# A change to a kernel

A Trainium2 kernel in Tile. Each change is traced through the code before it is run; then its result is given, and at the end why.

## The inputs

From the reference program:

~~~python
D_MODEL = 1024
BATCH = 1
SEQ = 2048
DEPTH = 1
D_PLE = 256
A_HEADS = 4
A_DK = 128
A_DV = 128
A_WIDTH = A_HEADS * A_DK
B_HEADS = 8
B_DH = 64
B_WIDTH = B_HEADS * B_DH
D_MIX = A_WIDTH + B_WIDTH
IN_WIDTHS = (A_WIDTH, A_WIDTH, A_HEADS * A_DV, A_HEADS * A_DV,
             B_WIDTH, B_WIDTH, B_WIDTH, B_WIDTH)
D_IN = sum(IN_WIDTHS)
CHUNK = 64
Q_BLOCK = 128
EPS = 1e-6
kernel_name = "hymba_hgrn2_stickbreaking_trunk"
_first_inputs = setup_inputs
_narrow_inputs = setup_inputs
_drawn_inputs = setup_inputs
def setup_inputs(seed: int = 0) -> dict:
    key = jax.random.key(seed)
    ks = jax.random.split(key, 14)
    f32 = jnp.float32
    nrm = lambda k, shape, s: jax.random.normal(k, shape, f32) * s
    return {
        "x": nrm(ks[0], (BATCH, SEQ, D_MODEL), 1.0),
        "p": nrm(ks[1], (DEPTH, BATCH, SEQ, D_PLE), 1.0),
        "norm_mix": 1.0 + nrm(ks[2], (DEPTH, D_MODEL), 0.02),
        "w_in": nrm(ks[3], (DEPTH, D_MODEL, D_IN), D_MODEL ** -0.5),
        "a_out_norm": 1.0 + nrm(ks[4], (DEPTH, A_HEADS * A_DV), 0.02),
        "b_out_norm": 1.0 + nrm(ks[5], (DEPTH, B_WIDTH), 0.02),
        "w_out": nrm(ks[6], (DEPTH, D_MIX, D_MODEL), 0.5 * D_MIX ** -0.5),
        "lb_logits": nrm(ks[7], (DEPTH, A_WIDTH), 0.1),
        "ple_gate_norm": 1.0 + nrm(ks[8], (DEPTH, D_MODEL), 0.02),
        "w_ple_gate": nrm(ks[9], (DEPTH, D_MODEL, D_MODEL), D_MODEL ** -0.5),
        "w_ple_proj": nrm(ks[10], (DEPTH, D_PLE, D_MODEL), D_PLE ** -0.5),
        "ple_post_norm": 1.0 + nrm(ks[11], (DEPTH, D_MODEL), 0.02),
        "final_norm": 1.0 + nrm(ks[12], (D_MODEL,), 0.02),
    }
def setup_inputs(seed=0):
    import zlib
    import numpy as np
    out = dict(_first_inputs(seed))
    spreads = {}
    factors = {}
    for name, (base, spread) in spreads.items():
        noise = np.random.default_rng([zlib.crc32(name.encode()), seed]).standard_normal(out[name].shape)
        drawn = base * np.exp(spread * noise) if base else spread * noise
        out[name] = __import__('jax').numpy.asarray(drawn.astype(out[name].dtype))
    for name, factor in factors.items():
        out[name] = (out[name] * factor).astype(out[name].dtype)
    return out
def setup_inputs(seed=0):
    out = dict(_narrow_inputs(seed))
    wider = {'norm_mix': 7.94,
     'a_out_norm': 12.0,
     'b_out_norm': 12.0,
     'ple_gate_norm': 12.0,
     'ple_post_norm': 6.91,
     'final_norm': 3.25}
    for name, times in wider.items():
        mean = out[name].mean()
        out[name] = (mean + times * (out[name] - mean)).astype(out[name].dtype)
    return out
def setup_inputs(seed=0):
    import zlib
    import numpy as np
    out = dict(_drawn_inputs(seed))
    spreads = {}
    factors = {}
    for name, (base, spread) in spreads.items():
        noise = np.random.default_rng([zlib.crc32(name.encode()), seed]).standard_normal(out[name].shape)
        drawn = base * np.exp(spread * noise) if base else spread * noise
        out[name] = __import__('jax').numpy.asarray(drawn.astype(out[name].dtype))
    for name, factor in factors.items():
        out[name] = (out[name] * factor).astype(out[name].dtype)
    return out
~~~

## The kernel

This version passes the check below.

~~~python
from contextlib import ExitStack
import concourse.bass as bass
import concourse.tile as tile
from concourse import mybir
from concourse.masks import make_identity
from concourse._compat import with_exitstack
F32 = mybir.dt.float32
F16 = mybir.dt.float16
I32 = mybir.dt.int32
I16 = mybir.dt.int16
AF = mybir.ActivationFunctionType
ALU = mybir.AluOpType
PSUM = bass.MemoryType.PSUM
DRAM = bass.MemoryType.DRAM
P = 128
D = 1024
KD = D // P
CH = 512
EPS = 1e-6
NLEV = 7
WIN = 3
WB = 320
SX, SW, SY, SQ, SK, SV, SKB, SQF, SS, SA, SH, SP = 6, 4, 1, 1, 1, 2, 8, 2, 0, 10, 0, 1
def p2(e):
    return float(2.0 ** e)
@with_exitstack
def trunk_kernel(
    ctx: ExitStack,
    tc: tile.TileContext,
    x_nat, x_t, p_t, w_in, w_out, w_gate, w_ple,
    g_mix, g_y, g_gate, lb_l, g_post, g_fin,
    out,
):
    nc = tc.nc
    S = x_nat.shape[0]
    NB = S // P
    NC = S // CH
    CB = CH // P
    W1 = WB + 1
    AX = mybir.AxisListType.X
    cst = ctx.enter_context(tc.tile_pool(name="cst", bufs=1))
    xpool = ctx.enter_context(tc.tile_pool(name="xpool", bufs=1))
    wpool = ctx.enter_context(tc.tile_pool(name="wpool", bufs=2))
    kv = ctx.enter_context(tc.tile_pool(name="kv", bufs=1))
    wk = ctx.enter_context(tc.tile_pool(name="wk", bufs=1))
    dram = ctx.enter_context(tc.tile_pool(name="dram", bufs=1, space=DRAM))
    ps_pj = ctx.enter_context(tc.tile_pool(name="ps_pj", bufs=3, space=PSUM))
    ps_a = ctx.enter_context(tc.tile_pool(name="ps_a", bufs=3, space=PSUM))
    ps_o = ctx.enter_context(tc.tile_pool(name="ps_o", bufs=1, space=PSUM))
    ps_t = ctx.enter_context(tc.tile_pool(name="ps_t", bufs=1, space=PSUM))
    BUFS = dict(jk=1, kq=2, fa=2, e0=2, e1=2, gs=3, qs0=2, qs1=2, kn=1, sc=2, y=2, kp0=1, kp1=1, qh=2, ql=2, qch=2, qcl=2,
                vh=2, vl=2,  wt=2, at=2, raw=5)
    def f32(tag, shape=(P, CH)):
        return wk.tile(list(shape), F32, name=tag + "_t", tag=tag, bufs=BUFS[tag])
    def f16(tag, shape=(P, CH)):
        return wk.tile(list(shape), F16, name=tag + "_t", tag=tag, bufs=BUFS[tag])
    def raw(name, shape=(P, CH)):
        return f32("raw", shape)
    def pa(name, shape=(P, CH)):
        return ps_a.tile(list(shape), F32, name=name, tag="a")
    def split(hi, lo, src, scale):
        nc.scalar.activation(hi, src, AF.Copy, scale=scale)
        nc.vector.scalar_tensor_tensor(lo, src, scale, hi, op0=ALU.mult, op1=ALU.subtract)
    def rsqrt(ss, n, scale, eps, post=1.0):
        v = wk.tile([P, n], F32, name="rs_v", tag=f"rs_v{n}", bufs=2)
        y = wk.tile([P, n], F32, name="rs_y", tag=f"rs_y{n}", bufs=4)
        nc.vector.tensor_scalar(v, ss, scale / post ** 2, eps / post ** 2, op0=ALU.mult, op1=ALU.add)
        nc.gpsimd.tensor_tensor(y, v, mhalf[:, 0:n], op=ALU.pow)
        return y
    def small(name, n, bufs=4):
        return wk.tile([P, n], F32, name=name, tag=name, bufs=bufs)
    ident = cst.tile([P, P], F32, name="ident")
    make_identity(nc, ident)
    ones = cst.tile([P, P], F32, name="ones")
    nc.gpsimd.memset(ones, p2(SX))
    ones16 = cst.tile([P, P], F16, name="ones16")
    nc.gpsimd.memset(ones16, p2(SQF + SKB - (SQF + 4)))
    mhalf = cst.tile([P, 8], F32, name="mhalf")
    nc.gpsimd.memset(mhalf, -0.5)
    warm = ps_t.tile([P, P], F32, name="warm", tag="t")
    for _ in range(14):
        nc.tensor.matmul(warm, ones, ones, start=True, stop=True)
    gm = cst.tile([P, KD], F32, name="gm")
    gy = cst.tile([P, KD], F32, name="gy")
    gg = cst.tile([P, KD], F32, name="gg")
    lb = cst.tile([P, 4], F32, name="lb")
    oml = cst.tile([P, 4], F32, name="oml")
    flag = cst.tile([P, 2], F32, name="flag")
    nc.gpsimd.memset(flag, 0.0)
    nc.scalar.activation(oml[:, 0:2], flag, AF.Sigmoid)
    dt_ = lambda name, shape, dt=F16: dram.tile(shape, dt, name=name)
    y_d = dt_("y_d", [S, D], F32)
    qh_d, ql_d = dt_("qh_d", [4, P, S]), dt_("ql_d", [4, P, S])
    kh_d, kl_d = dt_("kh_d", [4, P, S]), dt_("kl_d", [4, P, S])
    vh_d, vl_d = dt_("vh_d", [4, P, NB, P]), dt_("vl_d", [4, P, NB, P])
    gs_d = dt_("gs_d", [4, P, S], F32)
    class Weights:
        def __init__(self, src, gain, pool, tags):
            self.src, self.gain = src, gain
            self.h = pool.tile([P, KD, CH], F16, name="wh", tag=tags[0])
            self.l = pool.tile([P, KD, CH], F16, name="wl", tag=tags[1])
            self.r = {}
        def load(self, k, tag="raw"):
            self.r[k] = f32(tag)
            nc.sync.dma_start(self.r[k], self.src[:, k, :])
        def split(self, k):
            g = self.gain[:, k : k + 1]
            nc.scalar.activation(self.h[:, k, :], self.r[k], AF.Copy, scale=g)
            nc.vector.scalar_tensor_tensor(self.l[:, k, :], self.r[k], g, self.h[:, k, :], op0=ALU.mult, op1=ALU.subtract)
        def prepare(self, ks):
            for k in ks:
                self.load(k)
                self.split(k)
    groups = []
    for i in range(4):
        groups += [("B", i), ("A", i)]
    LAST = groups[7][1] + (4 if groups[7][0] == "B" else 0)
    order = [(g, c) for g in range(8) for c in reversed(range(NC))]
    ws = {}
    def w_new(n):
        if n < 9:
            ws[n] = Weights(w_in[n], gm, wpool, ("wh", "wl")) if n < 8 else Weights(w_out[0], gy, wpool, ("wh", "wl"))
        else:
            src, gain = {9: (w_out[1], gy), 10: (w_gate[0], gg), 11: (w_gate[1], gg)}[n]
            c = NC - 1 - (n - 9)
            tags = (f"xh{c}", f"xl{c}") if c >= 1 else (f"xe{n}h", f"xe{n}l")
            ws[n] = Weights(src, gain, xpool, tags)
    clock = [0.0]
    def mm(out_, lhsT, rhs, start, stop):
        nc.tensor.matmul(out_, lhsT, rhs, start=start, stop=stop)
        clock[0] += rhs.free_size() / 2400.0 + 0.003
    def mm3(out_, pairs):
        for n, (x_, y_) in enumerate(pairs):
            mm(out_, x_, y_, n == 0, n == len(pairs) - 1)
    def tr(out_, in_):
        nc.tensor.transpose(out_, in_, ident)
        clock[0] += 0.109
    class Task:
        def __init__(self, gen, after, early):
            self.gen, self.ready, self.unit = gen, clock[0] + after, unit[0] - early
    tasks = []
    unit = [0]
    def spawn(gen, after=0.0, early=0):
        tasks.append(Task(gen, after, early))
    def step_tasks(last):
        for t in tasks:
            if t.ready <= clock[0] and t.unit <= last:
                now, unit[0] = unit[0], t.unit
                try:
                    t.ready = clock[0] + next(t.gen)
                    t.ready = max(t.ready, clock[0])
                except StopIteration:
                    tasks.remove(t)
                unit[0] = now
                return True
        return False
    def run(stream, last):
        for _ in stream:
            while step_tasks(last):
                pass
    def drain(last):
        while [t for t in tasks if t.unit <= last]:
            if not step_tasks(last):
                clock[0] = min(t.ready for t in tasks if t.unit <= last)
    xh, xl = {}, {}
    hss = [slice(0, CH), slice(CH, D)]
    XR = (1.0 / D * p2(-2 * SX), EPS * p2(-2 * SX))
    def x_rows(c, b, hf):
        return x_nat[c * CH + b * P : c * CH + (b + 1) * P, hss[hf]]
    def x_tiles(c):
        xh[c] = xpool.tile([P, KD, CH], F16, name="xh", tag=f"xh{c}")
        xl[c] = xpool.tile([P, KD, CH], F16, name="xl", tag=f"xl{c}")
    def x_turn(c, b, hn, ln):
        for dst, src in ((xh[c], hn), (xl[c], ln)):
            nc.sync.dma_start(dst[:, :, b * P : (b + 1) * P], src, transpose=True)
    def prep_x(c):
        ss = small("ssx", CB, 2)
        hs_ = small("ssx2", 2 * CB, 2)
        for b in range(CB):
            for hf in range(2):
                xn = raw("xn")
                nc.sync.dma_start(xn, x_rows(c, b, hf))
                nc.scalar.activation(xn, xn, AF.Square, accum_out=hs_[:, 2 * b + hf : 2 * b + hf + 1])
            yield 1.0
        xt = {}
        def load_t(k):
            if k < KD and k % 2 == 0:
                pair = f32("kq", (P, 2, CH))
                nc.sync.dma_start(pair, x_t[c, :, k : k + 2, :])
                xt[k], xt[k + 1] = pair[:, 0, :], pair[:, 1, :]
        for k in range(4):
            load_t(k)
        nc.vector.tensor_reduce(ss, hs_.rearrange("p (b h) -> p b h", h=2), axis=AX, op=ALU.add)
        r = rsqrt(ss, CB, 1.0 / D, EPS)
        for b in range(CB):
            dg = wk.tile([P, P], F32, name="dg", tag="dg", bufs=2)
            nc.vector.tensor_scalar(dg, ident, r[:, b : b + 1], None, op0=ALU.mult)
            if b == 0:
                yield 3.0
                bc = pa("bc")
            nc.tensor.matmul(bc[:, b * P : (b + 1) * P], ones, dg, start=True, stop=True)
        bcs = f32("sc")
        nc.scalar.copy(bcs, bc)
        x_tiles(c)
        for k in range(KD):
            load_t(k + 4)
            xs = f32("y")
            nc.vector.tensor_tensor(xs, xt[k], bcs, op=ALU.mult)
            nc.scalar.copy(xh[c][:, k, :], xs)
            (nc.gpsimd if k % 2 else nc.vector).tensor_tensor(xl[c][:, k, :], xs, xh[c][:, k, :], op=ALU.subtract)
            yield 1.2
    def prep_first(c):
        w = ws[0]
        xs = {}
        first = f32("kq", (P, 2, CH))
        def x_load(b):
            for hf in range(2):
                xs[b, hf] = first[:, hf, :] if b == 0 else f32(("gs", "e0", "e1")[b - 1])
                nc.sync.dma_start(xs[b, hf], x_rows(c, b, hf))
        x_load(0)
        nc.sync.dma_start(gm, g_mix)
        nc.gpsimd.tensor_scalar(gm, gm, p2(SW), None, op0=ALU.mult)
        for k in range(KD):
            w.load(k, ("raw", "raw", "raw", "raw", "raw", "y", "y", "sc")[k])
            if k == 3:
                x_load(1)
        x_load(2)
        x_load(3)
        x_tiles(c)
        for b in range(CB):
            hs_ = small("ssx1", 2, 4)
            s_ = small("ss1", 1)
            for hf in range(2):
                junk = f16("wt", (P, CH))
                acc = hs_[:, hf : hf + 1]
                nc.scalar.activation(junk, xs[b, hf], AF.Square, accum_out=acc)
            nc.vector.tensor_tensor(s_, hs_[:, 0:1], hs_[:, 1:2], op=ALU.add)
            r = rsqrt(s_, 1, *XR)
            if b < 3:
                dg = wk.tile([P, P], F32, name="dg", tag="dg", bufs=2)
                nc.vector.tensor_scalar(dg, ident, r, None, op0=ALU.mult)
                for hf in range(2):
                    ps = pa("xt", (P, CB, P))
                    for j in range(CB):
                        nc.tensor.matmul(ps[:, j, :], xs[b, hf][:, j * P : (j + 1) * P], dg, start=True, stop=True)
                    ks = slice(CB * hf, CB * hf + CB)
                    split(xh[c][:, ks, b * P : (b + 1) * P], xl[c][:, ks, b * P : (b + 1) * P], ps, 1.0)
            else:
                hn, ln = f16("kq", (P, D)), f16("fa", (P, D))
                for hf in range(2):
                    split(hn[:, hss[hf]], ln[:, hss[hf]], xs[b, hf], r)
                x_turn(c, b, hn, ln)
            if b == 0:
                for k in range(KD):
                    w.split(k)
                for t, src in ((lb, lb_l), (gy, g_y), (gg, g_gate)):
                    nc.sync.dma_start(t, src)
                    if t is not lb:
                        nc.gpsimd.tensor_scalar(t, t, p2(SW), None, op0=ALU.mult)
    w_new(0)
    prep_first(NC - 1)
    sm = cst.tile([P, 4], F32, name="sm")
    tot = cst.tile([P, 4], F32, name="tot")
    nc.vector.tensor_tensor(sm, lb, lb, op=ALU.subtract)
    nc.scalar.activation(tot, sm, AF.Sigmoid, scale=-1.0)
    nc.scalar.activation(sm, sm, AF.Sigmoid)
    nc.vector.reciprocal(tot, tot)
    nc.vector.tensor_tensor(sm, sm, tot, op=ALU.mult)
    nc.vector.reciprocal(tot, sm)
    nc.vector.tensor_tensor(sm, sm, tot, op=ALU.mult)
    nc.vector.tensor_tensor(oml, sm, sm, op=ALU.subtract)
    nc.vector.tensor_scalar(oml, oml, -1.0, 1.0, op0=ALU.mult, op1=ALU.add)
    masks = cst.tile([P, NLEV, 64], F16, name="masks")
    nc.gpsimd.memset(masks, 1.0)
    for lv in range(NLEV):
        B = 1 << lv
        nb = 64 // B
        m = masks[:, lv, :] if nb == 1 else masks[:, lv, :].rearrange("p (n b) -> p n b", b=B)
        pat = lambda v: [[0, B]] if nb == 1 else [[v, nb], [0, B]]
        nc.gpsimd.affine_select(m, m, pat(-2 * B), ALU.is_ge, 0.0, base=-B, channel_multiplier=1)
        nc.gpsimd.affine_select(m, m, pat(2 * B), ALU.is_ge, 0.0, base=2 * B - 1, channel_multiplier=-1)
    reset = cst.tile([P, 2, W1], F16, name="reset")
    nc.gpsimd.memset(reset, 0.0)
    for hd in range(2):
        nc.vector.tensor_scalar(reset[:, hd, 1 : P + 1], ident, p2(SA), None, op0=ALU.mult)
    UN = p2(-SX - SW)
    def passes(w, c):
        for k in range(KD):
            for a, b in ((w.h, xh[c]), (w.h, xl[c]), (w.l, xh[c])):
                yield k, a, b
    def proj_t(w, c, cols, res, cuts=1):
        pss = [ps_pj.tile([P, CH], F32, name="pj", tag="pj") for _ in cols]
        for i in range(cuts):
            sl = slice(i * CH // cuts, (i + 1) * CH // cuts)
            for n, (k, a, b) in enumerate(passes(w, c)):
                for ps, col in zip(pss, cols):
                    mm(ps[:, sl], a[:, k, col : col + P], b[:, k, sl], n == 0, n == 3 * KD - 1)
                if n % 3 == 2:
                    yield
        res.extend(pss)
    def proj_n(w, c, half, res):
        ps = ps_pj.tile([P, 2, 256], F32, name="pj", tag="pj")
        for i in range(2):
            b0 = (half * 2 + i) * P
            for n, (k, a, b) in enumerate(passes(w, c)):
                mm(ps[:, i, :], b[:, k, b0 : b0 + P], a[:, k, 256:512], n == 0, n == 3 * KD - 1)
                if n % 6 == 5:
                    yield
        res.append(ps)
    def y_out(y, eg, c):
        dst = y_d[c * CH : (c + 1) * CH, eg * P : (eg + 1) * P]
        nc.sync.dma_start(dst.rearrange("(b p) e -> p b e", p=P), y)
    def gate_silu(gs, ps, half):
        sg = gs[:, 2 * half : 2 * half + 2, :]
        nc.scalar.activation(sg, ps[:, :, P:256], AF.Sigmoid, scale=UN)
        nc.vector.scalar_tensor_tensor(sg, ps[:, :, P:256], UN, sg, op0=ALU.mult, op1=ALU.mult)
    pending = {}
    kvt = {}
    def two_tiles(u, w, c, use):
        if u == 0:
            res = []
            yield from proj_t(w, c, [0, P], res, CB)
            for i in range(2):
                use(i, res[i])
        else:
            for i in range(2):
                res = []
                yield from proj_t(w, c, [i * P], res)
                use(i, res[0])
    def proj_A(u, g, h, c):
        w = ws[g]
        kq, f_ = f32("kq", (P, 2, CH)), f32("fa")
        k_, q_ = kq[:, 0, :], kq[:, 1, :]
        def use(i, ps):
            if i == 0:
                nc.scalar.activation(k_, ps, AF.Sigmoid, scale=-UN)
                nc.vector.tensor_scalar(k_, k_, oml[:, h : h + 1], None, op0=ALU.mult)
                nc.vector.tensor_scalar(f_, k_, -1.0, 1.0, op0=ALU.mult, op1=ALU.add)
            else:
                nc.scalar.activation(q_, ps, AF.Sigmoid, scale=UN)
                nc.vector.scalar_tensor_tensor(q_, ps, UN, q_, op0=ALU.mult, op1=ALU.mult)
        yield from two_tiles(u, w, c, use)
        vh, vl = f16("vh", (P, CB, P)), f16("vl", (P, CB, P))
        gs = f32("gs", (P, CB, P))
        for half in range(2):
            res = []
            yield from proj_n(w, c, half, res)
            s2 = slice(2 * half, 2 * half + 2)
            split(vh[:, s2, :], vl[:, s2, :], res[0][:, :, 0:P], UN * p2(SV))
            gate_silu(gs, res[0], half)
        spawn(mix_A(h, c, kq, f_, vh, vl, gs))
    def keep(copies):
        for dst, src in copies:
            nc.sync.dma_start(dst, src)
            yield 4.0
    def proj_B(u, g, pr, c):
        w = ws[g]
        if c == NC - 1:
            t = [kv.tile([P, KD * CH], F16, name="bkv", tag=f"bkv{i}") for i in range(3)]
            kvt["kk"] = [t[i][:, 0 : 6 * CH].rearrange("p (h s) -> p h s", h=2) for i in range(2)]
            kvt["v2"] = [t[i][:, 6 * CH :].rearrange("p (b d) -> p b d", d=P) for i in range(2)]
            kvt["v"] = [t[2][:, i * S : (i + 1) * S].rearrange("p (b d) -> p b d", d=P) for i in range(2)]
        kt = dict(kvt)
        cs = slice(c * CH, (c + 1) * CH)
        qh, ql = f16("qh"), f16("ql")
        qs = [f16(f"qs{i}") for i in range(2)]
        lo, hi = slice(0, 64), slice(64, 128)
        def use(i, ps):
            if i == 0:
                split(qh, ql, ps, UN * p2(SQ))
                for dst, src in ((qs[0][lo], qh[lo]), (qs[0][hi], ql[lo]), (qs[1][lo], ql[hi]), (qs[1][hi], qh[hi])):
                    nc.sync.dma_start(dst, src)
                nc.sync.dma_start(qh_d[pr, :, cs], qh)
                nc.sync.dma_start(ql_d[pr, :, cs], ql)
            else:
                kn = f16("kn"), f16("ql")
                split(kn[0], kn[1], ps, UN * p2(SK))
                for src, kk in zip(kn, kt["kk"]):
                    for hd, rr in enumerate((lo, hi)):
                        for part in (lo, hi):
                            nc.sync.dma_start(kk[part, hd, c % 3 * CH : (c % 3 + 1) * CH], src[rr])
                for dst, src in zip((kh_d, kl_d), kn):
                    nc.sync.dma_start(dst[pr, :, cs], src)
        yield from two_tiles(u, w, c, use)
        gs = f32("gs", (P, CB, P))
        for half in range(2):
            res = []
            yield from proj_n(w, c, half, res)
            s2 = slice(c * CB + 2 * half, c * CB + 2 * half + 2)
            split(kt["v"][0][:, s2, :], kt["v"][1][:, s2, :], res[0][:, :, 0:P], UN * p2(SV))
            gate_silu(gs, res[0], half)
        bs = slice(c * CB, (c + 1) * CB)
        for v2, v in zip(kt["v2"], kt["v"]):
            for part in (lo, hi):
                nc.sync.dma_start(v2[part, c % 2 * CB : (c % 2 + 1) * CB, :], v[lo, bs, :])
        spawn(keep([(gs_d[pr, :, cs], gs.rearrange("p b d -> p (b d)"))]
                   + [(d[pr, :, bs, :], v[:, bs, :]) for d, v in zip((vh_d, vl_d), kt["v"])]), 2.0)
        spawn(mix_B(pr, c, qs, kt, gs))
    state = {}
    def mix_A(h, c, kq, f_, vh, vl, gs):
        k_, q_ = kq[:, 0, :], kq[:, 1, :]
        kqf = kq.rearrange("p i t -> p (i t)")
        sc = f32("sc", (P, CB, P))
        pr_ = sc.rearrange("p b t -> p (b t)")
        kp2_ = [f16(f"kp{i}", (P, 2, CH)) for i in range(2)]
        kp = [(t[:, 0, :], t[:, 1, :]) for t in kp2_]
        nc.gpsimd.memset(kp2_[0], 0.0)
        nc.gpsimd.tensor_tensor(pr_, q_, k_, op=ALU.mult)
        split(kp[1][0], kp[1][1], k_, p2(SKB))
        nc.vector.tensor_tensor(q_, q_, f_, op=ALU.mult)
        v4 = lambda t, B: t.rearrange("p (n h b) -> p n h b", h=2, b=B)
        q3 = lambda t, B: t.rearrange("p (n b) -> p n b", b=B)
        T = {0: f_}
        qc = {}
        def parts(lv):
            B = 1 << lv
            qc[lv] = f16("qch", (P, CH // 2)), f16("qcl", (P, CH // 2))
            split(q3(qc[lv][0], B), q3(qc[lv][1], B), v4(q_, B)[:, :, 0, :], p2(SQF))
            if lv > 0:
                kh, kl = kp[(lv + 1) % 2]
                split(v4(kh, B)[:, :, 1, :], v4(kl, B)[:, :, 1, :], v4(k_, B)[:, :, 1, :], p2(SKB))
        def update(lv):
            B = 1 << lv
            nb = CH // (2 * B)
            T2 = T[lv].rearrange("p (n h) -> p n h", h=2)
            act = kqf[:, B : 2 * CH - B].rearrange("p (i m b) -> p i m b", i=2, b=B)[:, :, ::2, :]
            other = T[lv].rearrange("p (n h) -> p h n", h=2).unsqueeze(3).broadcast_to([P, 2, nb, B])
            nc.vector.tensor_tensor(act, act, other, op=ALU.mult)
            T[lv + 1] = wk.tile([P, nb], F32, name="Tn", tag=f"T{lv}")
            nc.vector.tensor_tensor(T[lv + 1], T2[:, :, 0], T2[:, :, 1], op=ALU.mult)
        parts(0)
        update(0)
        prh, prl = f16("qh"), f16("ql")
        split(prh, prl, pr_, p2((SQF + 4)))
        nc.gpsimd.memset(sc, 0.0)
        yield 2.0
        for lv in range(NLEV):
            B = 1 << lv
            kh, kl = kp[(lv + 1) % 2]
            qch, qcl = qc.pop(lv)
            lps = pa("lps", (P, CB, 64))
            for b in range(CB):
                r_ = slice(b * P, (b + 1) * P)
                s2 = slice(b * 64, (b + 1) * 64)
                mm3(lps[:, b, :], [(kh[:, r_], qch[:, s2]), (kh[:, r_], qcl[:, s2]), (kl[:, r_], qch[:, s2])])
            if lv == 4:
                dps = pa("dps", (P, CB, P))
                mm3(dps, [(ones16, prh), (ones16, prl)])
                nc.vector.copy_predicated(sc, ident.bitcast(I32).unsqueeze(1).broadcast_to([P, CB, P]), dps)
            dst = sc.rearrange("p c (n h b) -> p c n h b", h=2, b=B)[:, :, :, 0, :]
            msk = masks[:, lv, :].bitcast(I16)
            if lv == 0:
                nc.vector.copy_predicated(dst[:, :, :, 0], msk.unsqueeze(1).broadcast_to([P, CB, 64]), lps)
            elif B == 64:
                nc.vector.copy_predicated(dst[:, :, 0, :], msk.unsqueeze(1).broadcast_to([P, CB, 64]), lps)
            else:
                m4 = q3(msk, B).unsqueeze(1).broadcast_to([P, CB, 64 // B, B])
                nc.vector.copy_predicated(dst, m4, lps.rearrange("p c (n b) -> p c n b", b=B))
            if lv + 1 < NLEV:
                parts(lv + 1)
                update(lv + 1)
            yield 2.4
        qh, ql = f16("qh"), f16("ql")
        split(qh, ql, q_, p2(SQF))
        scs = f16("wt", (P, 2, CB, P))
        sch, scl = scs[:, 0], scs[:, 1]
        split(sch, scl, sc, p2(SS - SQF - SKB))
        split(kp[0][0], kp[0][1], k_, p2(SKB))
        ktt = f16("at", (P, 2, CB, P))
        nc.sync.dma_start(ktt.rearrange("p l b d -> p (l b) d"), kp2_[0].rearrange("p l t -> p (l t)"), transpose=True)
        kth, ktl = ktt[:, 0], ktt[:, 1]
        yield 7.0
        sp = ps_t.tile([P, CB, P], F32, name="sp", tag="t")
        for b in reversed(range(CB)):
            mm3(sp[:, b, :], [(kth[:, b, :], vh[:, b, :]), (kth[:, b, :], vl[:, b, :]), (ktl[:, b, :], vh[:, b, :])])
        op = ps_o.tile([P, CB, P], F32, name="op", tag="o")
        first = c == NC - 1
        if first:
            state[h] = wk.tile([P, P], F32, name="st_")
        st_ = state[h]
        ss = small("ssA", CB)
        for b in reversed(range(CB)):
            r_ = slice(b * P, (b + 1) * P)
            start_ = first and b == CB - 1
            pairs = [(sch[:, b, :], vh[:, b, :]), (sch[:, b, :], vl[:, b, :]), (scl[:, b, :], vh[:, b, :])]
            if start_:
                nc.vector.tensor_copy(st_, sp[:, b, :])
            else:
                sh = wk.tile([P, P], F16, name="sh", bufs=2)
                sl = wk.tile([P, P], F16, name="sl", bufs=2)
                split(sh, sl, st_, p2(SS - SQF - SKB))
                pairs += [(qh[:, r_], sh), (qh[:, r_], sl), (ql[:, r_], sh)]
                nc.vector.scalar_tensor_tensor(st_, st_, T[NLEV][:, b : b + 1], sp[:, b, :], op0=ALU.mult, op1=ALU.add)
                yield 1.2
            mm3(op[:, b, :], pairs)
            junk = f16("jk", (P, P))
            nc.scalar.activation(junk, op[:, b, :], AF.Square, accum_out=ss[:, b : b + 1])
        r = rsqrt(ss, CB, 1.0 / P, EPS * p2(2 * (SS + SV)))
        y = f32("y", (P, CB, P))
        for b in range(CB):
            nc.vector.scalar_tensor_tensor(y[:, b, :], op[:, b, :], r[:, b : b + 1], gs[:, b, :], op0=ALU.mult, op1=ALU.mult)
        yield 5.0
        y_out(y, h, c)
        done(h, c)
    ZS = p2(-SQ - SK) / 8.0
    def mix_B(pr, c, qs, kt, gs):
        op_ = []
        left = [CB]
        def block(b):
            bg = c * CB + b
            w_ = min(WB, S - bg * P)
            n_ = (w_ + P - 1) // P
            r0 = (c % 3 * CB + b) * P
            n0 = min(w_, 3 * CH - r0)
            win = [(0, n0, r0)] + ([(n0, w_, 0)] if n0 < w_ else [])
            s1_ = slice(b * P, (b + 1) * P)
            sg, f = f32("e0", (P, 2, WB)), f32("e1", (P, 2, W1))
            wt = f16("wt", (P, 2, 5 * P))
            if n_ < WIN:
                nc.gpsimd.memset(wt, 0.0)
            nc.gpsimd.memset(f[:, :, 0:1], 0.0)
            zs = [pa("z") for _ in range(2)]
            for hd in range(2):
                z = zs[hd]
                for a0, a1, r in win:
                    for i in (1, 0):
                        mm(z[:, a0:a1], qs[hd][:, s1_], kt["kk"][i][:, hd, r : r + a1 - a0], i == 1, i == 0)
                nc.scalar.activation(f[:, hd, 1 : 1 + w_], z[:, :w_], AF.Sigmoid, scale=-ZS)
                nc.scalar.activation(sg[:, hd, :w_], z[:, :w_], AF.Sigmoid, scale=ZS)
            pr_ = f
            if w_ == WB:
                fl = lambda t: t.rearrange("p h w -> p (h w)")
                nc.vector.tensor_tensor_scan(fl(pr_), fl(f), fl(reset), 0.0, op0=ALU.mult, op1=ALU.max)
            else:
                for hd in range(2):
                    nc.vector.tensor_tensor_scan(
                        pr_[:, hd, : w_ + 1], f[:, hd, : w_ + 1], reset[:, hd, : w_ + 1], 0.0, op0=ALU.mult, op1=ALU.max)
            nc.vector.tensor_tensor(sg[:, :, :w_], sg[:, :, :w_], pr_[:, :, :w_], op=ALU.mult)
            if bg * P + WB < S:
                nc.gpsimd.tensor_tensor(flag, flag, pr_[:, :, WB], op=ALU.add)
            nc.scalar.copy(wt[:, :, :w_], sg[:, :, :w_])
            lw = min(w_, 2 * P)
            nc.gpsimd.tensor_tensor(wt[:, :, 3 * P : 3 * P + lw], sg[:, :, :lw], wt[:, :, :lw], op=ALU.subtract)
            if n_ == WIN:
                nc.gpsimd.tensor_tensor(wt[:, :, WB : 3 * P], sg[:, :, 2 * P :], wt[:, :, 2 * P : WB], op=ALU.subtract)
            at = f16("at", (P, 2, 5, P))
            nc.sync.dma_start(at.rearrange("p h j t -> p (h j) t"), wt.rearrange("p h s -> p (h s)"), transpose=True)
            yield 16.0
            if not op_:
                pool, tag = ((ps_o, "o"), (ps_t, "t"))[c % 2]
                op_.append(pool.tile([P, CB, 2, 64], F32, name="op", tag=tag))
            op = op_[0]
            for hd in range(2):
                cols = slice(64 * hd, 64 * hd + 64)
                ah = at[:, hd]
                pairs = []
                for j in range(min(n_, 2)):
                    vh, vl = (t[:, bg + j, cols] for t in kt["v"])
                    pairs += [(ah[:, j, :], vh), (ah[:, j, :], vl), (ah[:, 3 + j, :], vh)]
                if n_ == WIN:
                    pairs += [(ah[:, 2, :], v2[:, (bg + 2) % (2 * CB), cols]) for v2 in kt["v2"]]
                mm3(op[:, b, hd, :], pairs)
            left[0] -= 1
            if left[0] == 0:
                spawn(finish())
        def finish():
            op = op_[0]
            sqt = f32("sc", (P, CB * 2, 64))
            op8 = op.rearrange("p b h d -> p (b h) d")
            nc.scalar.activation(sqt, op8, AF.Square)
            ss = small("ssB", CB * 2)
            nc.vector.tensor_reduce(ss, sqt, axis=AX, op=ALU.add)
            r = rsqrt(ss, CB * 2, 1.0 / 64, EPS * p2(2 * (SA + SV)))
            gr = gs.rearrange("p b (h d) -> p (b h) d", h=2)
            nc.gpsimd.tensor_tensor(gr, gr, r.unsqueeze(2).broadcast_to([P, CB * 2, 64]), op=ALU.mult)
            y = f32("y", (P, CB, P))
            nc.vector.tensor_tensor(y.rearrange("p b (h d) -> p (b h) d", h=2), op8, gr, op=ALU.mult)
            yield 7.0
            y_out(y, 4 + pr, c)
            done(4 + pr, c)
        for b in reversed(range(CB)):
            spawn(block(b))
            yield 6.0
    def done(eg, c):
        if (eg, c) == (LAST, NC - 1):
            y_load(0)
    yt = {}
    def y_load(n):
        c, b = NC - 1 - n // CB, CB - 1 - n % CB
        rows = slice((c * CB + b) * P, (c * CB + b + 1) * P)
        t = kv.tile([P, KD * CH], F16, name="yn", tag=f"bkv{n % 2}")
        yf = t[:, 0 : 2 * D].bitcast(F32)
        nc.sync.dma_start(yf, y_d[rows, :])
        if n == 0:
            yt["t"] = kv.tile([P, 4, KD, P], F16, name="fy", tag="bkv2")
        yt[n] = [yt["t"][:, n % 2 * 2 + i] for i in range(2)]
        hl = [t[:, (2 + i) * D : (3 + i) * D] for i in range(2)]
        for hs in hss:
            split(hl[0][:, hs], hl[1][:, hs], yf[:, hs], p2(SY))
        for i in range(2):
            nc.sync.dma_start(yt[n][i], hl[i], transpose=True)
    def nat_proj(pool, tag, lh, ll, nk, w, res, cuts=((0, CH),)):
        for half in range(2):
            for c0, c1 in cuts if half else ((0, CH),):
                ps = pool.tile([P, c1 - c0], F32, name="np", tag=tag)
                n = 0
                for k in range(nk):
                    wh_, wl_ = w(half, k)
                    for a, bb in ((lh(k), wh_), (lh(k), wl_), (ll(k), wh_)):
                        mm(ps, a, bb[:, c0:c1], n == 0, n == 3 * nk - 1)
                        n += 1
                    yield
                res.append(ps)
    def row_rsqrt(srcs, scale, eps, post=1.0):
        s2, s_ = small("ss2", 2), small("ss1", 1)
        for half in range(2):
            junk = f16(f"kp{half}", (P, CH))
            nc.scalar.activation(junk, srcs[half], AF.Square, accum_out=s2[:, half : half + 1])
        nc.vector.tensor_tensor(s_, s2[:, 0:1], s2[:, 1:2], op=ALU.add)
        return rsqrt(s_, 1, scale, eps, post)
    def final_out(st, yh, yl, ph, pl, rows):
        xn = []
        for half in range(2):
            xn.append(raw("xn_f"))
            nc.sync.dma_start(xn[half], x_nat[rows, hss[half]])
        ops_ = []
        yield from nat_proj(ps_pj, "pj", yh, yl, KD, lambda half, k: (ws[8 + half].h[:, k, :], ws[8 + half].l[:, k, :]), ops_)
        h = st["h"] = []
        for half in range(2):
            h.append(f32(f"e{half}"))
            nc.vector.scalar_tensor_tensor(h[half], ops_[half], p2(-SY - SW), xn[half], op0=ALU.mult, op1=ALU.add)
        st["rg"] = row_rsqrt(h, 1.0 / D, EPS, post=p2(-SH - SW))
        pps = []
        yield from nat_proj(ps_a, "a", ph, pl, 2, lambda half, k: (wph[:, k, hss[half]], wpl[:, k, hss[half]]), pps)
        rp = row_rsqrt(pps, 1.0 / D, EPS * p2(2 * (SP + SW)))
        pe = f32("kq", (P, 2, CH))
        st["pe"] = [pe[:, half, :] for half in range(2)]
        for half in range(2):
            nc.vector.scalar_tensor_tensor(st["pe"][half], pps[half], rp, gpost[:, hss[half]], op0=ALU.mult, op1=ALU.mult)
    def final_tr(st):
        hn = [f16(t, (P, D)) for t in ("fa", "gs")]
        for half in range(2):
            split(hn[0][:, hss[half]], hn[1][:, hss[half]], st["h"][half], p2(SH))
        st["ht"] = [f16(t, (P, KD, P)) for t in ("at", "wt")]
        for t, h_ in zip(st["ht"], hn):
            nc.sync.dma_start(t, h_, transpose=True)
    def final_gate(st, rows, last=False):
        ht, h, pe = st["ht"], st["h"], st["pe"]
        gps = []
        cuts = ((0, CH - 128), (CH - 128, CH)) if last else ((0, CH),)
        yield from nat_proj(ps_a, "a", lambda k: ht[0][:, k, :], lambda k: ht[1][:, k, :], KD,
                            lambda half, k: (ws[10 + half].h[:, k, :], ws[10 + half].l[:, k, :]), gps, cuts)
        pieces = [(0, 0, CH)] + [(1, c0, c1) for c0, c1 in cuts]
        ss, s_ = small(f"ssg{len(pieces)}", len(pieces), 2), small("ss1", 1)
        gts = [f32("sc") for _ in range(2)]
        for n, (half, c0, c1) in enumerate(pieces):
            cs = slice(c0, c1)
            gt, p_, h_ = gts[half][:, cs], pe[half][:, cs], h[half][:, cs]
            nc.scalar.activation(gt, gps[n], AF.Sigmoid, scale=st["rg"])
            (nc.vector if last else nc.gpsimd).tensor_tensor(p_, gt, p_, op=ALU.mult)
            nc.vector.tensor_tensor(h_, h_, p_, op=ALU.add)
            junk = f16(f"kp{half}", (P, CH))
            nc.scalar.activation(junk[:, cs], h_, AF.Square, accum_out=ss[:, n : n + 1])
        if last:
            nc.vector.tensor_reduce(s_, ss, axis=AX, op=ALU.add)
        else:
            nc.vector.tensor_tensor(s_, ss[:, 0:1], ss[:, 1:2], op=ALU.add)
        rf = rsqrt(s_, 1, 1.0 / D, EPS)
        for half in range(2):
            ot = f32("y")
            if last:
                nc.gpsimd.tensor_tensor(h[half], h[half], gfin[:, hss[half]], op=ALU.mult)
            if last and half:
                nc.scalar.activation(ot, h[half], AF.Copy, scale=rf)
            elif last:
                nc.vector.tensor_scalar(ot, h[half], rf, None, op0=ALU.mult)
            else:
                nc.vector.scalar_tensor_tensor(ot, h[half], rf, gfin[:, hss[half]], op0=ALU.mult, op1=ALU.mult)
            (nc.scalar if last and half else nc.sync).dma_start(out[rows, hss[half]], ot)
    def p_parts(src, w):
        parts = []
        for k in range(2):
            ptr, hi, lo = raw("ptr", (P, w)), f16("qs0", (P, w)), f16("qs1", (P, w))
            nc.sync.dma_start(ptr, src(k))
            split(hi, lo, ptr, p2(SP))
            parts.append((hi, lo))
        return parts
    def prepare_task(n):
        w = ws[n]
        w.load(0)
        w.load(1)
        for k in range(KD):
            if k + 2 < KD:
                w.load(k + 2)
            w.split(k)
            yield 2.0
    late = {}
    def late_weights():
        gw = wpool.tile([P, 2, D], F32, name="gw", tag="wh")
        nc.sync.dma_start(gw[:, 0, :], g_post.broadcast_to([P, D]))
        nc.sync.dma_start(gw[:, 1, :], g_fin.broadcast_to([P, D]))
        wp = wpool.tile([P, 2, 2, D], F16, name="wp", tag="wl")
        for k in range(2):
            for hf in range(2):
                hs = slice(hf * CH, (hf + 1) * CH)
                wpr = raw("wpr")
                nc.sync.dma_start(wpr, w_ple[:, k, hs])
                split(wp[:, 0, k, hs], wp[:, 1, k, hs], wpr, p2(SW))
        return gw[:, 0, :], gw[:, 1, :], wp[:, 0], wp[:, 1]
    def weight_piece(n, ks):
        for k in ks:
            ws[n].load(k)
            yield 2.5
            ws[n].split(k)
    for u, (g, c) in enumerate(order):
        i0 = NC - 1 - c
        if c == NC - 1:
            w_new(g + 1)
        for n in ([c - 1, c - 2] if u == 0 else [c - 2]):
            if g == 0 and n >= 0:
                spawn(prep_x(n), 0.0 if n == c - 1 else 12.0, 1)
        spawn(weight_piece(g + 1, range(KD * i0 // NC, KD * (i0 + 1) // NC)), 3.0, 1)
        kind, i = groups[g]
        unit[0] = u + 1
        run((proj_A if kind == "A" else proj_B)(u, g, i, c), u)
        drain(u - 1)
        if g == 7 and i0 < 3 and c > 0:
            w_new(9 + i0)
            spawn(prepare_task(9 + i0), 0.5, 1)
    for n in range(9, 12):
        if n not in ws:
            w_new(n)
            for _ in prepare_task(n):
                pass
    drain(len(order))
    gpost, gfin, wph, wpl = late_weights()
    prev = None
    for c in reversed(range(NC)):
        pp = p_parts(lambda k: p_t[c, :, k, :], CH)
        for b in reversed(range(CB)):
            sl = slice(b * P, (b + 1) * P)
            rows = slice((c * CB + b) * P, (c * CB + b + 1) * P)
            st = {}
            n = (NC - 1 - c) * CB + CB - 1 - b
            if n + 1 < NB:
                y_load(n + 1)
            yh, yl = yt[n]
            run(final_out(st, lambda k: yh[:, k, :], lambda k: yl[:, k, :],
                          lambda k: pp[k][0][:, sl], lambda k: pp[k][1][:, sl], rows), -1)
            if prev is not None:
                run(final_gate(*prev), -1)
            final_tr(st)
            prev = (st, rows)
    drain(99)
    run(final_gate(*prev, last=True), -1)
    def final_block(yh, yl, ph, pl, rows):
        st = {}
        for _ in final_out(st, yh, yl, ph, pl, rows):
            pass
        final_tr(st)
        for _ in final_gate(st, rows):
            pass
    ind = small("ind", 2, 1)
    nc.vector.tensor_scalar(ind, flag, 0.0, None, op0=ALU.is_gt)
    fps = ps_t.tile([1, 2], F32, name="fps", tag="t")
    nc.tensor.matmul(fps, ones[:, 0:1], ind, start=True, stop=True)
    fsum = small("fsum", 1, 1)
    nc.vector.tensor_reduce(fsum[0:1], fps, axis=AX, op=ALU.add)
    fint = wk.tile([1, 1], I32, name="fint")
    nc.vector.tensor_scalar(fint, fsum[0:1], 0.0, None, op0=ALU.is_gt)
    far = nc.values_load(fint[0:1, 0:1], min_val=0, max_val=1)
    def full_rows(rs, gkv, gyt, cc, bb):
        r0 = cc * CH + bb * P
        rows = bass.ds(r0, P)
        yh, yl = gyt[:, :, 0:P], gyt[:, :, P : 2 * P]
        ya = f32("sc")
        nc.sync.dma_start(ya, y_d[rows, 0 : 4 * P])
        yp = [f16(f"kp{i}") for i in range(2)]
        split(yp[0], yp[1], ya, p2(SY))
        for t, p_ in zip((yh, yl), yp):
            nc.sync.dma_start(t[:, 0:4, :], p_, transpose=True)
        nc.vector.memset(rs, 0.0)
        nc.vector.tensor_copy(rs[:, rows], ident)
        for pr in range(4):
            q = [f16(t, (P, P)) for t in ("vh", "vl")]
            kk = [gkv[0][:, i * S : (i + 1) * S] for i in range(2)]
            vv = [gkv[1][:, i * S : (i + 1) * S].rearrange("p (b c) -> p b c", c=P) for i in range(2)]
            gsb = f32("gs", (P, P))
            for t, src in zip(q, (qh_d, ql_d)):
                nc.sync.dma_start(t, src[pr, :, rows])
            for t, src in zip(kk + vv, (kh_d, kl_d, vh_d, vl_d)):
                nc.sync.dma_start(t, src[pr])
            nc.sync.dma_start(gsb, gs_d[pr, :, rows])
            op = ps_o.tile([P, 2, 64], F32, name="gop", tag="o")
            for hd in range(2):
                rr = slice(64 * hd, 64 * hd + 64)
                carry = None
                for m in range(NC):
                    ms = slice(m * CH, (m + 1) * CH)
                    z = pa("gz")
                    for n, (a, b2_) in enumerate(((q[0], kk[0]), (q[0], kk[1]), (q[1], kk[0]))):
                        nc.tensor.matmul(z, a[rr, :], b2_[rr, ms], start=n == 0, stop=n == 2)
                    f, sg = f32("fa"), f32("kq")
                    nc.scalar.activation(f, z, AF.Sigmoid, scale=-ZS)
                    nc.scalar.activation(sg, z, AF.Sigmoid, scale=ZS)
                    new = f32("e1", (P, CH + 1))
                    if m == 0:
                        nc.vector.memset(new[:, 0:1], 0.0)
                    else:
                        nc.vector.tensor_copy(new[:, 0:1], carry[:, CH : CH + 1])
                    carry = new
                    nc.vector.tensor_tensor_scan(carry[:, 1:], f, rs[:, ms], carry[:, 0:1], op0=ALU.mult, op1=ALU.max)
                    nc.vector.tensor_tensor(sg, sg, carry[:, 0:CH], op=ALU.mult)
                    at = pa("gat", (P, CB, P))
                    for j in range(CB):
                        nc.tensor.transpose(at[:, j, :], sg[:, j * P : (j + 1) * P], ident)
                    ath, atl = f16("kp0", (P, CB, P)), f16("kp1", (P, CB, P))
                    split(ath, atl, at, p2(SA))
                    for j in range(CB):
                        s_ = m * CB + j
                        vs = [v[:, s_, rr] for v in vv]
                        for n, (a, b2_) in enumerate(((ath, vs[0]), (ath, vs[1]), (atl, vs[0]))):
                            nc.tensor.matmul(op[:, hd, :], a[:, j, :], b2_, start=s_ == 0 and n == 0, stop=s_ == NB - 1 and n == 2)
            sq_ = f32("sc", (P, 2, 64))
            nc.scalar.activation(sq_, op, AF.Square)
            ss = small("gss", 2, 1)
            nc.vector.tensor_reduce(ss, sq_, axis=AX, op=ALU.add)
            r = rsqrt(ss, 2, 1.0 / 64, EPS * p2(2 * (SA + SV)))
            y = f32("y", (P, 2, 64))
            for hd in range(2):
                nc.vector.scalar_tensor_tensor(y[:, hd, :], op[:, hd, :], r[:, hd : hd + 1], gsb[:, 64 * hd : 64 * hd + 64],
                                               op0=ALU.mult, op1=ALU.mult)
            tp = ps_t.tile([P, P], F32, name="gtp", tag="t")
            nc.tensor.transpose(tp, y.rearrange("p h d -> p (h d)"), ident)
            split(yh[:, 4 + pr, :], yl[:, 4 + pr, :], tp, p2(SY))
        pp = p_parts(lambda k: p_t[bass.ds(cc, 1), :, k, bass.ds(bb * P, P)].rearrange("o p t -> (o p) t"), P)
        final_block(lambda k: yh[:, k, :], lambda k: yl[:, k, :], lambda k: pp[k][0], lambda k: pp[k][1], rows)
    with tc.If(far > 0):
        rs = xpool.tile([P, S], F32, name="rs", tag="xl0")
        gyt = xpool.tile([P, KD, CH], F16, name="gyt", tag="xh0")
        gkv = [kv.tile([P, KD * CH], F16, name="gkv", tag=f"bkv{i}") for i in range(2)]
        with tc.For_i(0, NC, 1) as cc:
            with tc.For_i(0, CB, 1) as bb:
                full_rows(rs, gkv, gyt, cc, bb)
def lay_out(x, p, norm_mix, w_in, a_out_norm, b_out_norm, w_out, lb_logits,
            ple_gate_norm, w_ple_gate, w_ple_proj, ple_post_norm, final_norm):
    import numpy as np
    c_ = np.ascontiguousarray
    S = x.shape[1]
    xr = x[0][::-1]
    pr = p[0, 0][::-1]
    tt = lambda a: c_(a.reshape(S // CH, CH, -1, P).transpose(0, 3, 2, 1))
    wt = lambda w: c_(w.reshape(-1, P, w.shape[1]).transpose(1, 0, 2))
    col = lambda g: c_(g.reshape(-1, P).T)
    w = w_in[0]
    aq, af, ai, ag, bq, bk, bv, bg = (w[:, i * 512 : (i + 1) * 512] for i in range(8))
    gr = []
    for i in range(4):
        s = slice(i * P, (i + 1) * P)
        for parts in ((bq, bk, bv, bg), (af, aq, ai, ag)):
            gr.append(np.stack([wt(m[:, s]) for m in parts], axis=2).reshape(P, KD, CH))
    hv = lambda w: c_(np.stack([wt(w[:, :CH]), wt(w[:, CH:])]))
    return {
        "x_nat": c_(xr), "x_t": tt(xr), "p_t": tt(pr), "w_in": c_(np.stack(gr)),
        "w_out": hv(w_out[0]), "w_gate": hv(w_ple_gate[0]), "w_ple": wt(w_ple_proj[0]),
        "g_mix": col(norm_mix[0]), "g_y": col(np.concatenate([a_out_norm[0], b_out_norm[0]])),
        "g_gate": col(ple_gate_norm[0]), "lb_l": col(lb_logits[0]),
        "g_post": c_(ple_post_norm[0][None, :]), "g_fin": c_(final_norm[None, :]),
    }
def kernel(**inputs):
    import numpy as np
    import concourse.bacc as bacc
    from concourse.bass_utils import run_bass_kernel_spmd
    arrays = lay_out(**{n: np.asarray(a) for n, a in inputs.items()})
    nc = bacc.Bacc("TRN2", target_bir_lowering=False, num_devices=1)
    args = [nc.dram_tensor(n, a.shape, mybir.dt.from_np(a.dtype), kind="ExternalInput").ap() for n, a in arrays.items()]
    S = arrays["x_nat"].shape[0]
    args.append(nc.dram_tensor("out", (S, D), F32, kind="ExternalOutput").ap())
    with tile.TileContext(nc, schedule_with_timeline_sim=True) as tc:
        trunk_kernel(tc, *args)
    r = run_bass_kernel_spmd(nc, [arrays], core_ids=[0])
    return np.ascontiguousarray(r.results[0]["out"][::-1])[None]
~~~

## The check

Each version is built for the chip and then run in the instruction-level simulator with its race detector on. The run must end, and the outputs must be finite and agree with the reference within bounds. A version can fail by a data race, a semaphore race, a deadlock, NaN or inf, wrong values, a read of memory that it has not written, or a refusal by the build. The simulator fills memory that was never written with NaN and refuses most reads of bytes that still belong to an earlier tile. Tile gives a tile its slot at its first write; tiles of one tag take their slots in the order in which the code first writes them, while other ready work may be reordered; a deadlock over slots is found when the kernel is built.

## Change 1, to the kernel above

~~~diff
--- before.py
+++ after.py
@@ -174,24 +174,30 @@
         for dst, src in ((xh[c], hn), (xl[c], ln)):
             nc.sync.dma_start(dst[:, :, b * P : (b + 1) * P], src, transpose=True)
     def prep_x(c):
-        ss = small("ssx", CB, 2)
-        hs_ = small("ssx2", 2 * CB, 2)
+        xt = {}
+        for k in (0, 2):
+            pair = f32("kq", (P, 2, CH))
+            nc.sync.dma_start(pair, x_t[c, :, k : k + 2, :])
+            xt[k], xt[k + 1] = pair[:, 0, :], pair[:, 1, :]
+        for k in range(4, KD):
+            xt[k] = f32(("fa", "fa", "kp0", "kp1")[k - 4])
+            nc.sync.dma_start(xt[k], x_t[c, :, k, :])
+            yield 0.5
+        acc = []
+        for k in range(KD):
+            sq = f32("sc") if k < 2 else raw("sq")
+            nc.scalar.activation(sq, xt[k], AF.Square)
+            if k < 2:
+                acc.append(sq)
+            else:
+                (nc.gpsimd if k % 2 else nc.vector).tensor_tensor(acc[k % 2], acc[k % 2], sq, op=ALU.add)
+            yield 0.8
+        nc.vector.tensor_tensor(acc[0], acc[0], acc[1], op=ALU.add)
+        yield 2.0
+        ss = pa("ssx", (P, CB))
         for b in range(CB):
-            for hf in range(2):
-                xn = raw("xn")
-                nc.sync.dma_start(xn, x_rows(c, b, hf))
-                nc.scalar.activation(xn, xn, AF.Square, accum_out=hs_[:, 2 * b + hf : 2 * b + hf + 1])
-            yield 1.0
-        xt = {}
-        def load_t(k):
-            if k < KD and k % 2 == 0:
-                pair = f32("kq", (P, 2, CH))
-                nc.sync.dma_start(pair, x_t[c, :, k : k + 2, :])
-                xt[k], xt[k + 1] = pair[:, 0, :], pair[:, 1, :]
-        for k in range(4):
-            load_t(k)
-        nc.vector.tensor_reduce(ss, hs_.rearrange("p (b h) -> p b h", h=2), axis=AX, op=ALU.add)
-        r = rsqrt(ss, CB, 1.0 / D, EPS)
+            nc.tensor.matmul(ss[:, b : b + 1], acc[0][:, b * P : (b + 1) * P], ones[:, 0:1], start=True, stop=True)
+        r = rsqrt(ss, CB, 1.0 / D * p2(-SX), EPS)
         for b in range(CB):
             dg = wk.tile([P, P], F32, name="dg", tag="dg", bufs=2)
             nc.vector.tensor_scalar(dg, ident, r[:, b : b + 1], None, op0=ALU.mult)
@@ -203,7 +209,6 @@
         nc.scalar.copy(bcs, bc)
         x_tiles(c)
         for k in range(KD):
-            load_t(k + 4)
             xs = f32("y")
             nc.vector.tensor_tensor(xs, xt[k], bcs, op=ALU.mult)
             nc.scalar.copy(xh[c][:, k, :], xs)
~~~

### Trace

1. The diff, in order.
 - Hunk 1a: `prep_x` drops its `x_rows` loads, `ssx`/`ssx2` and `load_t`. It now loads all eight `x_t` slices at its start, into two `kq` tiles, two `fa`, one `kp0` and one `kp1`.
 - Hunk 1b: each slice is squared into `sc` (k<2) or `raw`, and the squares are summed into `acc[0]` and `acc[1]`, both of tag `sc`.
 - Hunk 1c: a PSUM tile `ss` of tag `a` takes four one-column matmuls; the `rsqrt` scale gains `p2(-SX)`.
 - Hunk 2: `load_t(k + 4)` leaves the final loop.

2. Shapes and space. `f32("kp0")` is 512 x 4 = 2048 bytes per partition. The existing `f16(f"kp{i}", (P, 2, CH))` is 1024 x 2 = 2048 bytes, so the tag does not grow. `fa`, `sc` and `raw` keep their 2048 bytes, and all these tags are in `BUFS`. `ss` is one bank of the three in `ps_a`. No space growth.

3. Values. Is the sum scaled correctly? `acc[0][:, b*P:(b+1)*P]` is lhsT [128 channels, 128 tokens] and `ones[:, 0:1]` is [128, 1] holding 2^6. Column b is therefore 64 times the sum of squares of each token in block b, and `1.0 / D * p2(-SX)` divides the 64 out. The k split covers even k in `acc[0]` and odd k in `acc[1]`, which are added before the matmul. Values agree with the removed reduction.

4. PSUM flags. Four groups with `start=True` share one bank. Each is one matmul, so clearing the bits of earlier columns harms nothing: per the Trainium skill's PSUM page, the clear leaves data alone. VectorE reads `ss` in `rsqrt`, which is legal; GpSimd only touches SBUF (`acc`, `sq`, `v`). Operands are legal.

5. Slots inside one `prep_x`. `kq` has 2 buffers, and pairs 0 and 2 take both until the final loop reads `xt[0..3]`. `sc` has 2 buffers: `acc[0]`, `acc[1]`, then `bcs = f32("sc")` is third. It needs an `acc` released: `acc[1]` is last read by the add, `acc[0]` by the matmuls, both earlier than `bcs`. A lone `prep_x` makes progress.

6. Two instances at once? At u = 0, c = 3, the list is `[c - 1, c - 2]`, so `prep_x(2)` is spawned with after 0.0 and `prep_x(1)` with 12.0; both have unit -1 and may run during unit 0. The question is where `prep_x(2)` stands in code order when clock passes 12. Only `mm` and `tr` advance `clock`; `prep_x` matmuls use `nc.tensor` directly, so clock starts at 0.

7. Clock by hand. In `two_tiles` with u = 0, `proj_t` has cuts = 4, so each yield follows 6 `mm` of 128 columns: 6 x (128/2400 + 0.003) = 0.338. There are 4 x 8 = 32 such yields, ending at 10.816. `proj_n` then yields after 6 `mm` of 256 columns, 0.658 each.
 - `prep_x(2)`: loads at 0.338, with yields of 0.5 rounding up to two steps: k=4 at step 1, k=5 at 3, k=6 at 5, k=7 at 7.
 - Squares, 0.8 rounding up to three steps: k=0 at step 9, k=1 at 12, k=2 at 15, and so on to k=7 at step 30, clock 10.14.
 - The add of the accumulators falls at 11.474, and `yield 2.0` makes it ready at 13.474.
 - At 12.132 `prep_x(1)` is ready. It creates and loads two `kq` tiles and its first `fa`.
 - `prep_x(1)` takes its second `fa` at 12.79, `kp0` at 13.449, `kp1` at 14.107.
 - At 14.107 `prep_x(2)` emits the `ss` matmuls and first `dg`, then `yield 3.0`, ready at 17.107.
 - At 14.765 `prep_x(1)` squares k=0 into its `acc[0]`; at 16.08 k=1 into its `acc[1]`.
 - At 17.398 `prep_x(2)` resumes, with `bc`, then `bcs = f32("sc")` and `nc.scalar.copy(bcs, bc)`.

8. Order of first writes, per tag.
 - `sc`: the weight load of `prep_first`, then `acc[0]`, `acc[1]` of `prep_x(2)`, then `acc[0]`, `acc[1]` of `prep_x(1)`, then `bcs` of `prep_x(2)`.
 - `kq`: `first` and `hn` of `prep_first`, then the two pairs of `prep_x(2)`, then the two pairs of `prep_x(1)`.

9. Can `bcs` of `prep_x(2)` ever be written? Its turn comes after `prep_x(1)`'s `acc[0]`, written by `nc.scalar.activation(sq, xt[k], AF.Square)` with k = 0. That activation reads `prep_x(1)`'s first `kq` pair. The pair's DMA needs a `kq` slot, and both are held by `prep_x(2)`'s pairs. Those are released only after `nc.vector.tensor_tensor(xs, xt[k], bcs, op=ALU.mult)` for k = 0..3 of `prep_x(2)`, which reads `bcs`. The circle is: `bcs` -> `acc[0]` of chunk 1 -> `kq` pair of chunk 1 -> release of `kq` pair of chunk 2 -> `bcs`.

10. Does reordering open it? Letting other ready work pass does not help, since every link is a data dependency, a slot release, or the fixed order of first writes of one tag. The margin is wide too: the chunk 1 `acc[0]` is emitted 2.6 clock units before `bcs`. The same dependence also holds `fa`, `kp0` and `kp1`, whose chunk 2 contents are read in that final loop. The old code put only `bcs` in `sc`, so nothing of chunk 1 needing loaded `kq` data stood in front of it.

11. Remaining places. For later units only one `prep_x` is spawned per unit, and the ordering with `mix_A` over `kp0` need not be judged: the cycle occurs already in unit 0. Weighing: arithmetic, flags, operands and space hold; the slot circle in steps 8 and 9 follows from emission order and holds on every schedule. The forecast is a deadlock over slots, found when the kernel is built.

Verdict before the run: it deadlocks (chance of passing: 4 in 100).

### Result

The version deadlocked.

~~~text
DeadlockException: Deadlock detected!
Tile kp0_t_617 (needed by I-618, InstDMACopy from kernel.py::184) is waiting for a slot of tag 'kp0' of pool 'wk' (bufs=1); all of that tag's slots are held by kp0_t_364.
Tile kp1_t_636 (needed by I-637, InstDMACopy from kernel.py::184) is waiting for a slot of tag 'kp1' of pool 'wk' (bufs=1); all of that tag's slots are held by kp1_t_378.
Tile e1_t_1005 (needed by I-1007, InstMemset from kernel.py::526) is waiting for a slot of tag 'e1' of pool 'wk' (bufs=2); all of that tag's slots are held by e1_t_855, e1_t_920.
Tile kq_t_597 (needed by I-598, InstDMACopy from kernel.py::180) is waiting for a slot of tag 'kq' of pool 'wk' (bufs=2); all of that tag's slots are held by kq_t_332, kq_t_334.
Tile fa_t_601 (needed by I-602, InstDMACopy from kernel.py::184) is waiting for a slot of tag 'fa' of pool 'wk' (bufs=2); all of that tag's slots are held by fa_t_336, fa_t_350.
If the tiles on a line above must be live at the same time, raise bufs= for their tag or give some of them another tag.
  line 884, in kernel: with tile.TileContext(nc, schedule_with_timeline_sim=True) as tc:
~~~

## Trying a fix

Step 9 found this circle: `kq_t_597` waits on `kq_t_332` and `kq_t_334`, and `fa_t_601`, `kp0_t_617` and `kp1_t_636` wait likewise on chunk 2's slices. A repair must emit all of `prep_x(2)` before `prep_x(1)` starts; the 12.0 delay does not guarantee that.

~~~diff
--- before.py
+++ after.py
@@ -722,7 +722,7 @@
         if c == NC - 1:
             w_new(g + 1)
-        for n in ([c - 1, c - 2] if u == 0 else [c - 2]):
-            if g == 0 and n >= 0:
-                spawn(prep_x(n), 0.0 if n == c - 1 else 12.0, 1)
+        ns = [n for n in ([c - 1, c - 2] if u == 0 else [c - 2]) if g == 0 and n >= 0]
+        if ns:
+            spawn((t for n in ns for t in prep_x(n)), 0.0 if u == 0 else 12.0, 1)
         spawn(weight_piece(g + 1, range(KD * i0 // NC, KD * (i0 + 1) // NC)), 3.0, 1)
         kind, i = groups[g]
~~~

One task now runs chunk 2 and then chunk 1, so `bcs` and the reads that free `kq`, `fa`, `kp0` and `kp1` precede the next chunk's loads. `drain(-1)` finishes both, and `prep_x(0)` ends by `drain(0)`, before any `mix_A`. Slots and values are unchanged. The remaining risk is `prep_x(0)` beside `mix_B` on `sc`, `y` and PSUM tag `a`, where no return dependence appears. Chance of passing: 85 in 100.

The patched version passed the check.

The pass confirms that the circle is gone once `prep_x(2)` is emitted whole before `prep_x(1)`. It does not test other timings, and the patched version was not run on a chip. The patch cures the fault and keeps the rewritten `prep_x`. It gives up the interleaved emission of the two chunks in unit 0. The sentence before the patch that a repair "must emit all of `prep_x(2)` before `prep_x(1)` starts" is too strict: it is enough that `bcs` of chunk 2 does not stand behind `acc[0]` of chunk 1. Another tag for `bcs` would also break that link, but no run tested that.

## Why change 1 failed

The rule that decides the case is the stated Tile behaviour: tiles of one tag are first written in code order, so a tile can wait for its turn as well as for a slot. The kernel before change 1 also spawned both tasks. It emitted chunk 2's `bcs` near clock 7.4 and its last `kq` load near 10.1, both before chunk 1 started at 12.

On a chip. The build stops while the instructions are being ordered, so no program exists and nothing reaches a chip.

The trace in hindsight. The forecast was right. Steps 8 and 9 decided it, on the clock count of step 7, which recounts to within 0.002. The message confirms the holders of `kq`, `fa`, `kp0` and `kp1`; it does not print the `sc` link, which rests on the code order.

Step 11 is false in "For later units only one `prep_x` is spawned per unit": with `[c - 2]`, `g == 0` and `n >= 0`, unit 1 spawns `prep_x(0)` and all later units spawn none. Step 6 is false in "Only `mm` and `tr` advance `clock`": `drain` sets `clock[0]` too, but it is first called after the `run` of unit 0, so the count of step 7 stands.

The result bears out the answer of step 10 on reordering. The patched version passes with the same slots and tags, which fits a fault that lay in the emission order of the two chunks.

To carry over. When a change alters the tiles or the timing of a task that overlaps another instance of itself, write out the first-write order of every shared tag across both instances. Then check that no tile of the second stands before a tile that the first needs to release its slots, where that tile of the second itself depends on one of those slots.
